# A change to a kernel

A Trainium2 kernel in raw Bass. Each change is traced through the code before it is run; then its result is given, and at the end why.

## The inputs

From the reference program:

~~~python
D_MODEL = 1024
BATCH = 1
SEQ = 1024
DEPTH = 1
CHUNK = 64
HEAD_DIM = 64
RWKV_WIDTH = D_MODEL // 2
RWKV_HEADS = RWKV_WIDTH // HEAD_DIM
ATTN_WIDTH = D_MODEL - RWKV_WIDTH
ATTN_HEADS = ATTN_WIDTH // HEAD_DIM
KV_HEADS = 2
GQA_GROUP = ATTN_HEADS // KV_HEADS
KV_WIDTH = KV_HEADS * HEAD_DIM
WINDOW = 128
WINDOW_CHUNKS = WINDOW // CHUNK
DECAY_LORA = 64
AAA_LORA = 64
GATE_LORA = 128
D_FF = -(-8 * D_MODEL // (3 * 256)) * 256
NORM_EPS = 1e-6
GN_EPS = 64e-5
L2_EPS = 1e-12
NEG_INF = -1e30
RWKV_IN_WIDTH = 3 * RWKV_WIDTH + DECAY_LORA + AAA_LORA + GATE_LORA
IN_WIDTH = RWKV_IN_WIDTH + ATTN_WIDTH + 2 * KV_WIDTH
kernel_name = "hybrid_rwkv7_swa_sink_alibi_block"
_drawn_inputs = setup_inputs
def setup_inputs(seed: int = 0) -> dict:
    key = jax.random.key(seed)
    ks = jax.random.split(key, 24)
    nrm = lambda k, shape, s: jax.random.normal(k, shape, jnp.float32) * s
    L = DEPTH
    return {
        "x": nrm(ks[0], (BATCH, SEQ, D_MODEL), 1.0),
        "norm_mix_g": 1.0 + nrm(ks[1], (L, D_MODEL), 0.02),
        "w_in": nrm(ks[2], (L, D_MODEL, IN_WIDTH), D_MODEL ** -0.5),
        "mu_shift": jax.random.uniform(ks[3], (L, RWKV_IN_WIDTH), jnp.float32),
        "w0": nrm(ks[4], (L, RWKV_WIDTH), 0.5),
        "w_up": nrm(ks[5], (L, DECAY_LORA, RWKV_WIDTH), DECAY_LORA ** -0.5),
        "a0": nrm(ks[6], (L, RWKV_WIDTH), 0.5),
        "a_up": nrm(ks[7], (L, AAA_LORA, RWKV_WIDTH), AAA_LORA ** -0.5),
        "g_up": nrm(ks[8], (L, GATE_LORA, RWKV_WIDTH), GATE_LORA ** -0.5),
        "k_k": 0.85 + nrm(ks[9], (L, RWKV_WIDTH), 0.05),
        "k_a": 1.0 + nrm(ks[10], (L, RWKV_WIDTH), 0.05),
        "r_k": nrm(ks[11], (L, RWKV_HEADS, HEAD_DIM), 0.1),
        "gn_g": 1.0 + nrm(ks[12], (L, RWKV_WIDTH), 0.02),
        "gn_b": nrm(ks[13], (L, RWKV_WIDTH), 0.02),
        "sinks": nrm(ks[14], (L, ATTN_HEADS), 1.0),
        "w_out": nrm(ks[15], (L, D_MODEL, D_MODEL), D_MODEL ** -0.5),
        "norm_ffn_g": 1.0 + nrm(ks[16], (L, D_MODEL), 0.02),
        "w_gate_up": nrm(ks[17], (L, D_MODEL, 2 * D_FF), D_MODEL ** -0.5),
        "w_down": nrm(ks[18], (L, D_FF, D_MODEL), D_FF ** -0.5),
        "norm_final_g": 1.0 + nrm(ks[19], (D_MODEL,), 0.02),
    }
def setup_inputs(seed=0):
    import zlib
    import numpy as np
    out = dict(_drawn_inputs(seed))
    spreads = {}
    factors = {'norm_mix_g': 3.053,
     'k_k': 36.311,
     'gn_g': 21.847,
     'gn_b': 21.98,
     'sinks': 25.272,
     'norm_ffn_g': 4.128,
     'norm_final_g': 8.056}
    for name, (base, spread) in spreads.items():
        noise = np.random.default_rng([zlib.crc32(name.encode()), seed]).standard_normal(out[name].shape)
        drawn = base * np.exp(spread * noise) if base else spread * noise
        out[name] = __import__('jax').numpy.asarray(drawn.astype(out[name].dtype))
    for name, factor in factors.items():
        out[name] = (out[name] * factor).astype(out[name].dtype)
    return out
~~~

## The kernel

This version passes the check below. Parts that the changes do not touch are left out, as marked.

~~~python
from contextlib import ExitStack
import numpy as np
import concourse.bass as bass
from concourse import mybir
ALU = mybir.AluOpType
ACT = mybir.ActivationFunctionType
AX_X = mybir.AxisListType.X
F32 = mybir.dt.float32
F32R = mybir.dt.float32r
U32 = mybir.dt.uint32
P = 128
T = 1024
D = 1024
NT = T // P
KD = D // P
HD = 64
H = 8
NP = H // 2
# ... lines 19 to 22 left out
FF = 2816
HALF = 512
GROUPS = [6, 8, 8]
PLAIN = 2
PAIRS = FF // P - PLAIN
BAND = 192
DECAY = float(np.exp(-0.5))
# ... lines 30 to 35 left out
R_MU, R_A0, R_KK, R_KA, R_RK, R_GG, R_GB, R_N1, R_N2, R_END = np.cumsum(
    [0, NRW, NP, NP, NP, NP, NP, NP, KD, KD]).tolist()
# ... lines 38 to 62 left out
def hybrid_block(nc, x_t, par_in, w_in, w0, w_up, a_up, g_up, sinks, w_out, w_gate_up, w_down, norm_final_g,
                 consts, bias_in, out):
    root = ExitStack()
    def sem(name):
        return root.enter_context(nc.semaphore(name))
    BASE = (nc.sbuf_base + 31) // 32 * 32
    K = 1024
    def at(name, kb, shape, dt=F32):
        return nc.alloc_sbuf_tensor_at(name, shape, dt, offset=BASE + int(kb * K))
# ... lines 72 to 74 left out
    x_dram = nc.dram_tensor("x1_scratch", (P, KD, T), F32, kind="Internal").ap()
    h_dram = nc.dram_tensor("hid_scratch", (FF // P, P, T), F32, kind="Internal").ap()
    d_i = nc.dram_tensor("inv_scratch", (64 * (16 * P + 16),), F32, kind="Internal").ap()
    with root:
# ... lines 79 to 112 left out
            def result(self, eng, job, t):
                b = self.bank_of[job]
                eng.wait_ge(full[b], self.before(job, t) + 1)
                return bank[b]
            def emptied(self, eng, job, t):
                eng.wait_ge(free[self.bank_of[job]], self.before(job, t) + 1)
            def read(self, ins, job):
                ins.then_inc(free[self.bank_of[job]], 1)
        class Order:
            def __init__(self, eng, name):
                self.eng, self.sem, self.n, self.turn, self.per = eng, sem(name), 0, 0, 0
            def __call__(self, ins):
                ins.then_inc(self.sem, 1)
                self.n += 1
                self.eng.wait_ge(self.sem, self.turn + self.n)
            def tile(self, t, per):
                assert self.per in (0, per) and (not self.per or self.n == self.origin + per)
                if not self.per:
                    self.origin, self.per = self.n, per
                self.turn, self.n = t * per, self.origin
            def leave(self, tiles):
                assert self.n == self.origin + self.per
                self.n, self.turn, self.per = self.origin + self.per * tiles, 0, 0
        cst = at("cst", 0, [P, C_END])
        par = at("par", 7.0625, [P, R_END])
# ... lines 138 to 185 left out
        S, Sn = at("S", 142, [P, NP, P]), at("Sn", 144, [P, NP, P])
# ... lines 187 to 192 left out
        LA, LV, LM, LY = (at(n, kb, [64, w]) for n, kb, w in (("LA", 197, 320), ("LV", 198.5, 320), ("LM", 200, 512),
# ... lines 194 to 196 left out
        x1 = at("x1", 72, [P, KD, T])
        RING2 = 104
        x1hi, x1lo = at("x1hi", 128, [P, KD, T], F32R), at("x1lo", 160, [P, KD, T], F32R)
        xsq = at("xsq", 192, [P, 2, T])
# ... lines 201 to 207 stand in the diff
        sum1, sum2, land_c = at("sum1", 100, [P, HALF]), at("sum2", 102, [P, HALF]), at("land_c", 100, [P, 2, HALF])
        raw_a = at("raw_a", 104, [P, 4, HALF])
        strips = at("strips", 128, [P, 4, 2, HALF])
        raw_b = at("raw_b", 160, [P, 4, 2, HALF])[:, :, 1, :]
        p1 = [strips[:, i, 1, :] for i in range(2)]
        p5, sum4 = (strips[:, i, 1, :] for i in (2, 3))
# ... lines 214 to 226 left out
        class Layer:
# ... lines 228 to 235 left out
            def load(self, sp, s, turn, tile, rows=0, first=False):
                if not first:
                    sp.wait_ge(self.ring.lo_ready, 2 * turn + (2 * self.t0 + s - 1))
                sp.dma_start(self.ring.raw[:, s, 0:self.kt, :],
                             self.view[bass.ds(tile, 1), :, rows:rows + self.kt, :].rearrange("o p k c -> (o p) k c")
                             ).then_inc(self.ring.landed[s], 16)
            def split_hi(self, act, s, turn, first=False):
                act.wait_ge(self.ring.landed[s], 16 * turn + (16 * self.t0 + 16))
                if isinstance(turn, int) and turn == self.first and self.follows is not None:
                    self.follows.J.result(act, f"{s}1", turn - 1)
                elif isinstance(turn, int) and turn == 0 and self.prev is not None:
                    self.prev.J.result(act, f"{s}1", self.prev.n - 1)
                elif not first:
                    act.wait_ge(full[self.J.bank_of[f"{s}1"]], self.J.before(f"{s}1", turn))
                act.activation(self.ring.hi[:, s, 0:self.kt, :], self.ring.raw[:, s, 0:self.kt, :], ACT.Copy
                               ).then_inc(self.ring.hi_ready, 1)
            def split_lo(self, dve, s, turn):
                dve.wait_ge(self.ring.hi_ready, 2 * turn + (2 * self.t0 + s + 1))
                dve.tensor_tensor(self.ring.lo[:, s, 0:self.kt, :], self.ring.raw[:, s, 0:self.kt, :],
                                  self.ring.hi[:, s, 0:self.kt, :].bitcast(F32), ALU.subtract
                                  ).then_inc(self.ring.lo_ready, 1)
# ... lines 257 to 273 left out
            def some(self, pe, s, half, turn, ahi, alo, ks, low, high, ready):
                if low == 0:
                    pe.wait_ge(self.ring.lo_ready, 2 * turn + (2 * self.t0 + s + 1))
                    self.J.claim(pe, f"{s}{half}", turn)
                c = slice(half * HALF, half * HALF + HALF)
                for n in range(low, high):
                    if s == half == 0:
                        ready(n)
                    for i, (wpart, apart) in enumerate(((self.ring.hi, ahi), (self.ring.hi, alo), (self.ring.lo, ahi))):
                        mm = pe.matmul(bank[self.J.bank_of[f"{s}{half}"]][:, :], wpart[:, s, ks[n], :], apart[:, ks[n], c],
                                       start=n == 0 and i == 0, stop=n == len(ks) - 1 and i == 2)
                if high == len(ks):
                    self.J.done(mm, f"{s}{half}")
# ... lines 287 to 297 left out
        ring1, ring2 = Ring("ring1", RING1), Ring("ring2", RING2)
# ... lines 299 to 391 left out
        def stage1_vector(dve):
            dve.memset(small[:, 32:33], EPS).then_inc(s_c0, 1)
            dve.wait_ge(s_par, 16)
            def low(k):
                dve.wait_ge(s_hh, k + 1)
                dve.scalar_tensor_tensor(hlo[:, k, :], xin[:, k, :], par[:, R_N1 + k:R_N1 + k + 1],
                                         hhi[:, k, :].bitcast(F32), ALU.mult, ALU.subtract).then_inc(s_hl, 1)
# ... lines 399 to 427 left out
                dve.tensor_scalar(dg[:, t, :], ident, small[:, 16 + t:17 + t], None, ALU.mult).then_inc(s_dg, 1)
            for n in range(2):
# ... lines 430 to 436 stand in the diff
        s_zd = sem("s_zd")
        s_rnx, s_tm, s_gm = sem("s4_rnx"), sem("s4_tm"), sem("s4_gm")
        s_sqr, s_nrm, s_root, s_rn, s_prod = (sem(f"s4_{n}") for n in ("sq", "nrm", "root", "rn", "prod"))
# ... lines 440 to 606 left out
        def stage2_tensor(pe):
# ... lines 608 to 616 left out
            def sums(p):
                if p == 0:
                    VT.claim(pe, "ss", 0)
                pe.wait_ge(s_sqr, p + 1)
                for t in range(NT):
                    mm = pe.matmul(bank[7][:, 8 * t + 2 * p:8 * t + 2 * p + 2], sq[:, t * P:(t + 1) * P],
                                   cst[:, C_PAIR:C_PAIR + 2], start=t == 0 and p == 0, stop=t == NT - 1 and p == NP - 1,
                                   skip_group_check=True)
                mm.then_inc(s_ssp, 1) if p < NP - 1 else VT.done(mm, "ss")
# ... lines 626 to 637 left out
            def last_turns(turn, s, half):
# ... lines 639 to 644 left out
                elif 6 <= n <= 9:
                    if n == 6:
                        pe.wait_ge(s_wd, 1)
                        pe.wait_ge(s_wup, 32)
                        pe.wait_ge(s_z2, 4)
                    decay(2 * n - 12, 2 * n - 11)
            for turn in range(nsh, NIN // 2):
# ... lines 652 to 658 stand in the diff
                 [(f"sc{p}", p) for p in range(NP)] + [("rn", 0), ("g", 7), ("bs", 1)])
# ... lines 660 to 676 left out
        def stage3_gpsimd(pool):
# ... lines 678 to 894 left out
        class Plan:
# ... lines 896 to 907 left out
            def result(self, eng, job, t):
                b, n = self.at[job, t]
                eng.wait_ge(full[b], n + 1)
                return bank[b]
            def bank(self, job, t):
                return bank[self.at[job, t][0]]
            def emptied(self, eng, job, t):
                b, n = self.at[job, t]
                eng.wait_ge(free[b], n + 1)
            def read(self, ins, job, t):
                ins.then_inc(free[self.at[job, t][0]], 1)
        def plan_cum(t):
            return [("cum0", t, 1), ("cum1", t, 7)] if t < NT else []
        def plan_next(t):
            return ([("bt", t, 0), ("kt", t, 3)] if t < NT - 1 else []) + (
                [("k2", t, 1), ("k3", t, 7)] if t < NT else [])
# ... lines 924 to 933 stand in the diff
            order5 += [("R", t, 0), ("O", t, 5), ("U", t, 2)]
            order5 += ([("S", t, 3)] if t < NT - 1 else []) + plan_k(t + 1) + plan_next(t + 1) + plan_b(t + 2)
        C = Plan(order5 + [("ot", NT - 1, 7)])
        OUT = Layer(ring2, w_out, KD, KD // 2)
        s_m, s_mlo, s_xr = sem("s_mhi"), sem("s_mlo"), sem("s_xr")
# ... lines 939 to 1244 left out
        def stage5_vector(dve):
# ... lines 1246 to 1332 left out
            for t in range(NT):
# ... lines 1334 to 1354 left out
                if not last:
# ... lines 1356 to 1358 left out
                    for e in range(2):
                        r = slice(HD * e, HD * e + HD)
                        ins = dve.tensor_tensor(Sn[r, :, r], b[r, :].rearrange("p (a n) -> p a n", a=NP)[:, :, r],
# ... lines 1362 to 1369 left out
                ins = dve.tensor_tensor(oc[:, :, :], o, mean.unsqueeze(2).to_broadcast([P, H, HD]), ALU.subtract)
# ... lines 1371 to 1382 left out
        s_x1, s_xsq, s_x1hi, s_x1lo, s_acc, s_dg2 = (sem(f"s6_{n}") for n in ("x1", "xsq", "x1hi", "x1lo", "acc", "diag"))
        N2 = Jobs([("col", 4), ("rs0", 4), ("rs1", 5)])
        N2.end(1)
        def layer_of(b):
# ... lines 1387 to 1392 stand in the diff
            C.result(sp, "y21", NT - 1)
            for s in range(2):
                OUT.load(sp, s, 0, s, first=True)
            C.result(sp, "U", NT - 1)
            sp.dma_start(x1[:, 4:8, :], x_t[:, 4:8, :]).then_inc(s_xr, 16)
            for s in range(2):
                OUT.load(sp, s, 1, 2 + s)
            for k in range(KD):
                s = k % 2
                if k + 4 < KD:
                    OUT.load(sp, s, (k + 4) // 2, k + 4)
# ... lines 1404 to 1410 stand in the diff
                    OUT.products(pe, s, turn, mhi, mlo)
        def norm2_tensor(pe):
# ... lines 1413 to 1428 left out
            return between
        def stage6_scalar(act):
# ... lines 1431 to 1436 stand in the diff
                act.wait_ge(s_mlo, KD)
                act.activation(x1hi[:, k, :], x1[:, k, :], ACT.Copy, scale=par[:, R_N2 + k:R_N2 + k + 1]).then_inc(s_x1hi, 1)
# ... lines 1439 to 1448 stand in the diff
                b = N2.result(act, f"rs{half}", 0)
                N2.read(act.activation(rsb2[:, half * HALF:(half + 1) * HALF], b[:, :], ACT.Copy), f"rs{half}")
        def stage6_vector(dve):
# ... lines 1452 to 1459 left out
            for k in range(KD):
# ... lines 1461 to 1464 left out
                for half in range(2):
# ... lines 1466 to 1469 left out
                    dve.sem_inc(s_x1, 1)
                if k >= 2:
                    add_squares(k - 1)
                dve.wait_ge(s_x1hi, k + 1)
# ... lines 1474 to 1493 stand in the diff
        gu_order, slot, place, parts = [], {}, {}, {}
        for i, j in enumerate(("p1", "p6", "p5", "p2", "p7", "p3", "p4")):
# ... lines 1496 to 1506 left out
        for n in range(PAIRS):
# ... lines 1508 to 1518 stand in the diff
            if (j, n) in parts:
                eng.wait_ge(s_part, parts[j, n] + 1)
            else:
                V.result(eng, CHAIN[j], n)
        def raw_tiles(n):
            return raw_b if n % 2 else raw_a
# ... lines 1525 to 1528 left out
        def landing(f):
            g = group_of(f)
# ... lines 1531 to 1537 stand in the diff
            return sum(landing(g)[0] == i for g in range(f))
        def stage7_sync(sp):
            for s in range(2):
                GUC.load(sp, s, 1, 1 + s * FF // P)
            def load(n):
                for s in range(2):
                    f = n + PLAIN
                    sp.dma_start(raw_tiles(n)[:, 2 * s:2 * s + 2, :],
                                 w_gate_up[f + s * FF // P, :, :, :].rearrange("p (a k) c -> p a (k c)", a=2)
                                 ).then_inc(s_raw[n % 2], 16)
# ... lines 1548 to 1559 stand in the diff
            spill(0)
            GUC.J.result(sp, "11", 1)
            load(1)
            spill(1)
            for n in range(PAIRS):
                sp.wait_ge(s_alo, place["p4", n] + 1)
                if n + 2 < PAIRS:
# ... lines 1567 to 1578 stand in the diff
            for k in range(KD - 1):
                sp.dma_start(x1[:, k, :], x_dram[:, k, :]).then_inc(s_xr2[k // 4], 16)
            spill(PAIRS - 1 + PLAIN)
            sp.wait_ge(s_hl7, GROUPS[0])
# ... lines 1583 to 1649 stand in the diff
                if j in ("p1", "p2", "p4"):
                    act.wait_ge(s_raw[n % 2], 32 * (n // 2) + 32)
                else:
                    act.wait_ge(s_sums, 4 * n + {"p5": 1, "p6": 2, "p7": 3, "p3": 4}[j])
                if n == 0:
                    act.wait_ge(s_tlo, 4)
                act.activation(ahi[:, slot[j], :], weight_part(j, n), ACT.Copy).then_inc(s_ahi, 1)
            def hidden_high(f):
                g = group_of(f)
                i, src = landing(f)
                if g == 0:
# ... lines 1661 to 1680 stand in the diff
                high(j, 0)
            def keep_p1(n):
# ... lines 1683 to 1685 left out
                act.activation(p1[n % 2], V.bank("X", n)[:, :], ACT.Copy).then_inc(s_p1, 1)
# ... lines 1687 to 1689 left out
            for n in range(PAIRS):
                more = n + 1 < PAIRS
# ... lines 1692 to 1710 stand in the diff
                    high("p3", n + 1)
# ... lines 1712 to 1715 left out
                if more:
                    if n + 2 < PAIRS:
                        high("p1", n + 2)
                    high("p4", n + 1)
                else:
# ... lines 1721 to 1737 stand in the diff
            def gate(f):
                for half, c in enumerate((lows, highs)):
                    b = GUC.J.result(dve, f"0{half}", f)
                    if f:
                        dve.wait_ge(s_sil, 2 * f - 1 + half)
                    GUC.J.read(dve.tensor_tensor(gat[half][:, :], b[:, :], rsb2[:, c], ALU.mult), f"0{half}")
# ... lines 1744 to 1760 stand in the diff
                                  ).then_inc(s_alo, 1)
            def hidden_low(f):
                g = group_of(f)
                dve.wait_ge(s_hh7, f + 1)
                hi, lo = (m[:, f - first_of[g], :].rearrange("p (a n) -> p a n", a=2) for m in HID[g])
# ... lines 1766 to 1785 stand in the diff
                dve.wait_ge(s_sil, 2 * f)
                dve.tensor_tensor(gat[1][:, :], y, p1[n % 2], ALU.add).then_inc(s_u2, 1)
# ... lines 1788 to 1795 stand in the diff
                V.emptied(dve, "X", n)
                dve.sem_inc(s_gat, 1)
                if more:
                    low("p5", n + 1)
# ... lines 1800 to 1828 stand in the diff
                    hidden_low(4)
                    hidden_low(5)
# ... lines 1831 to 1856 stand in the diff
            for s in range(2):
                GUC.products(pe, s, 1, x1hi, x1lo)
# ... lines 1859 to 1892 left out
            for gi, layer in enumerate(DN):
# ... lines 1894 to 1909 stand in the diff
                first_half_tensor(pe, 4 * s)
                DN[-1].products(pe, s, DN[-1].n - 1, *HID[-1])
        s_gf, s_sq8, s_sum, s_rms, s_inv, s_fa, s_fb, s_out = (
            sem(f"s8_{n}") for n in ("gain", "sq", "sum", "rms", "inv", "fin_a", "fin_b", "out"))
        FA = Jobs([(f"{n}", 4 + n) for n in range(4)])
# ... lines 1915 to 1929 stand in the diff
        def first_half_vector(dve, t0):
# ... lines 1931 to 1935 left out
        def stage8_sync(sp):
            DN[-2].J.result(sp, "11", DN[-2].n - 1)
            sp.dma_start(gfin[:, :], norm_final_g.unsqueeze(0).to_broadcast([P, D])).then_inc(s_gf, 16)
            for t in range(NT):
                sp.wait_ge(s_fa, t + 1)
                sp.wait_ge(s_fb, t + 1)
# ... lines 1942 to 1950 stand in the diff
        def stage8_scalar(act):
# ... lines 1952 to 1971 left out
        def stage8_vector(dve):
            for n in range(2):
# ... lines 1974 to 1979 left out
                for t in range(4 * n, 4 * n + 4):
# ... lines 1981 to 1984 left out
                    dve.sem_inc(s_fb, 1)
        with nc.Block() as block:
            @block.sync
            def _(sp):
                for stage in (stage1_sync, stage2_sync, stage3_sync, stage5_sync, stage6_sync, stage7_sync, stage8_sync):
# ... lines 1990 to 1996 stand in the diff
                for stage in (stage1_tensor, stage2_tensor, stage3_tensor, stage5_tensor, stage6_tensor, stage7_tensor,
# ... lines 1998 to 2009 left out
def by_tiles(w):
    rows, cols = w.shape
    return np.ascontiguousarray(w.reshape(rows // P, P, cols // P, P).transpose(2, 1, 0, 3))
def packed(inputs):
    a = {name: np.asarray(v) for name, v in inputs.items()}
    rows = [a[n][0].reshape(-1, P) for n in ("mu_shift", "a0", "k_k", "k_a", "r_k", "gn_g", "gn_b", "norm_mix_g",
# ... lines 2016 to 2022 left out
def kernel(**inputs):
# ... lines 2024 to 2028 left out
    given.update(consts=constants(), alibi=alibi())
    for name, a in given.items():
        arrays[f"in_{name}"] = a
        args.append(nc.dram_tensor(f"in_{name}", a.shape, mybir.dt.from_np(a.dtype), kind="ExternalInput").ap())
    args.append(nc.dram_tensor("out_0", (1, T, D), F32, kind="ExternalOutput").ap())
# ... lines 2034 to 2036 left out
~~~

## The check

Each version is built for the chip and then run in the instruction-level simulator with its race detector on. The run must end, and the outputs must be finite and agree with the reference within bounds. A version can fail by a data race, a semaphore race, a deadlock, NaN or inf, wrong values, a read of memory that it has not written, or a refusal by the build. The simulator fills memory that was never written with NaN and refuses most reads of bytes that still belong to an earlier tile.

## Change 1, to the kernel above

~~~diff
--- before.py
+++ after.py
@@ -201,7 +201,8 @@
         dg2 = at("dg2", 192, [P, NT, P])
         rsb2 = at("rsb2", 200, [P, T])
         rms2 = small[:, 48:56]
-        sil, hid, land = at("sil", 192, [P, T]), at("hid", 196, [P, T]), at("land", 192, [P, 3, T])
+        sil, land = at("sil", 192, [P, T]), at("land", 192, [P, 2, T])
+        hid = [at("hid0", 124, [P, T]), at("hid1", 196, [P, T])]
         gat = [at("gat0", 5.0625, [P, HALF]), at("gat1", 204, [P, HALF])]
         thi, tlo = at("thi", 8, [P, 4, 4, HALF], F32R), at("tlo", 40, [P, 4, 4, HALF], F32R)
         ahi, alo = at("ahi", 72, [P, 7, HALF], F32R), at("alo", 86, [P, 7, HALF], F32R)
@@ -430,7 +431,7 @@
                 b = JR.result(dve, f"rs{n}", 0)
                 JR.read(dve.tensor_copy(rsb[:, n * HALF:(n + 1) * HALF], b[:, :]), f"rs{n}")
             JR.emptied(dve, "rs1", 0)
-        s_shift, s_praw, s_att, s_z2, s_ks = sem("s_shift"), sem("s_praw"), sem("s_att"), sem("s_z2"), sem("s_ks")
+        s_shift, s_att, s_z2, s_ks = sem("s_shift"), sem("s_att"), sem("s_z2"), sem("s_ks")
         s_wd, s_gd, s_ssp = sem("s_wd"), sem("s_gd"), sem("s_ssp")
         s_aup, s_wup, s_gup, s_sgo, s_vd = sem("s_aup"), sem("s_wup"), sem("s_gup"), sem("s_sgo"), sem("s_vd")
         s_sgd = [sem("s_sgd0"), sem("s_sgd1")]
@@ -652,7 +653,7 @@
                 for s in range(2):
                     IN.products(pe, s, turn, hhi, hlo, after=lambda half: last_turns(turn, s, half))
         s_bias, s_snk, s_zp = sem("s_bias"), sem("s_snk"), sem("s_zp")
-        s_q, s_st, s_sc, s_mx, s_pe, s_pn, s_pv = (sem(f"s3_{n}") for n in ("q", "v", "sc", "mx", "exp", "norm", "pv"))
+        s_q, s_st, s_mx, s_pe, s_pn, s_pv = (sem(f"s3_{n}") for n in ("q", "v", "mx", "exp", "norm", "pv"))
         B = Jobs([(f"a{n}", (4 + n) % 8) for n in range(8)])
         B.end(1)
         A = Jobs([(f"pt{p}", 4 + p % 2) for p in range(NP)] + [("pv", 6)],
@@ -924,10 +925,10 @@
         def plan_k(t):
             return [("k0", t, 4), ("k1", t, 6)] if t < NT else []
         def plan_b(t):
-            return [("b0", t, 4), ("b1", t, 6), ("b2", t, 1), ("b3", t, 7)] if t < NT else []
+            return [("b0", t, 4), ("b1", t, 6), ("b2", t, 2), ("b3", t, 5)] if t < NT else []
         order5 = plan_cum(0) + plan_b(0) + plan_cum(1) + plan_k(0) + plan_next(0) + plan_b(1)
         for t in range(NT):
-            order5 += [("xa0", t, 2), ("xa1", t, 5), ("t10", t, 0), ("t11", t, 6), ("y10", t, 4), ("y11", t, 5)]
+            order5 += [("xa0", t, 1), ("xa1", t, 7), ("t10", t, 0), ("t11", t, 6), ("y10", t, 4), ("y11", t, 5)]
             order5 += [("ot", t - 1, 7)] if t else []
             order5 += [("x10", t, 2), ("x11", t, 3)] + plan_cum(t + 2)
             order5 += [("t20", t, 0), ("t21", t, 6), ("y20", t, 4), ("y21", t, 5)]
@@ -1387,6 +1388,20 @@
             return OUT if b < KD else following[0]
         def turn_of(b):
             return b % KD // 2
+        def moved_high(act, i, n, strip):
+            act.wait_ge(s_tb, n)
+            act.activation(thi[:, i, :, :], strip, ACT.Copy).then_inc(s_thi, 1)
+        def moved_low(dve, i, n, strip):
+            dve.wait_ge(s_thi, n)
+            dve.tensor_tensor(tlo[:, i, :, :], strip, thi[:, i, :, :].bitcast(F32), ALU.subtract).then_inc(s_tlo, 1)
+        def block_sums(dve, k0, k1):
+            a, b = x1[:, k0:k1, 0:HALF], x1[:, k0:k1, HALF:T]
+            c, d = x1[:, 4 + k0:4 + k1, 0:HALF], x1[:, 4 + k0:4 + k1, HALF:T]
+            dve.wait_ge(s_xscale, 4 + k1)
+            dve.tensor_tensor(b, d, b, ALU.subtract).then_inc(s_tb, 1)
+            dve.tensor_tensor(d, d, a, ALU.subtract).then_inc(s_tb, 1)
+            dve.wait_ge(s_tb, 6 if k0 else 3)
+            dve.tensor_tensor(c, c, d, ALU.subtract).then_inc(s_tb, 1)
         def stage6_sync(sp):
             C.result(sp, "b3", NT - 1)
             sp.dma_start(x1[:, 0:4, :], x_t[:, 0:4, :]).then_inc(s_xr, 16)
@@ -1404,7 +1419,7 @@
                 elif k + 4 < KD + 2:
                     GUC.load(sp, s, 0, s * FF // P)
                 sp.wait_ge(s_x1, 2 * k + 2)
-                sp.dma_start(x_dram[:, k, :], x1[:, k, :]).then_inc(s_xs[k // 4], 16)
+                sp.dma_start(x_dram[:, k, :], x1[:, k, :]).then_inc(s_xs[k], 16)
         def stage6_tensor(pe):
             for turn in range(1, OUT.n):
                 for s in range(2):
@@ -1431,6 +1446,10 @@
             act.wait_ge(s_mix, NT)
             for n in range(4, KD):
                 mix_high(act, n)
+            def scaled(k):
+                act.wait_ge(s_xs[k], 16)
+                act.wait_ge(s_x1lo, k + 1)
+                act.activation(x1[:, k, :], x1[:, k, :], ACT.Copy, scale=par[:, R_N2 + k:R_N2 + k + 1]).then_inc(s_xscale, 1)
             for k in range(KD):
                 layer_of(k + 2).split_hi(act, k % 2, turn_of(k + 2))
                 act.wait_ge(s_x1, 2 * k + 2)
@@ -1439,10 +1458,12 @@
                 if k >= 2:
                     act.wait_ge(s_acc, k - 1)
                 act.activation(xsq[:, k % 2, :], x1[:, k, :], ACT.Square).then_inc(s_xsq, 1)
-            for k in range(KD):
-                act.wait_ge(s_xs[k // 4], 64)
-                act.wait_ge(s_x1lo, k + 1)
-                act.activation(x1[:, k, :], x1[:, k, :], ACT.Copy, scale=par[:, R_N2 + k:R_N2 + k + 1]).then_inc(s_xscale, 1)
+                if k >= 2:
+                    scaled(k - 2)
+            scaled(KD - 2)
+            OUT.J.result(act, "11", OUT.n - 1)
+            moved_high(act, 1, 1, x1[:, 0:4, 0:HALF])
+            scaled(KD - 1)
             b = N2.result(act, "col", 0)
             N2.read(act.activation(rms2, b[:, 0:NT], ACT.Sqrt, bias=small[:, 32:33], scale=1.0 / D), "col")
             for half in range(2):
@@ -1474,20 +1495,28 @@
                 dve.scalar_tensor_tensor(x1lo[:, k, :], x1[:, k, :], par[:, R_N2 + k:R_N2 + k + 1],
                                          x1hi[:, k, :].bitcast(F32), ALU.mult, ALU.subtract).then_inc(s_x1lo, 1)
             add_squares(KD - 1)
+            dve.wait_ge(s_xscale, 4)
+            dve.tensor_tensor(x1[:, 0:4, 0:HALF], x1[:, 0:4, HALF:T], x1[:, 0:4, 0:HALF], ALU.subtract).then_inc(s_tb, 1)
+            dve.wait_ge(s_tb, 1)
+            block_sums(dve, 0, 3)
+            moved_low(dve, 1, 1, x1[:, 0:4, 0:HALF])
             N2.emptied(dve, "col", 0)
             dve.reciprocal(rms2, rms2).then_inc(s_dg2, 1)
             dve.wait_ge(s_dg2, 1)
             dve.wait_ge(s_acc, KD - 1)
             for t in range(NT):
                 dve.tensor_scalar(dg2[:, t, :], ident, rms2[:, t:t + 1], None, ALU.mult).then_inc(s_dg2, 1)
-        s_gat, s_sil, s_hida, s_hidb, s_spill, s_hh7, s_hl7 = (
-            sem(f"s7_{n}") for n in ("gat", "sil", "hid_a", "hid_b", "spill", "hh", "hl"))
-        s_xs, s_xscale, s_tb, s_thi, s_tlo = [sem("s7_x1spill0"), sem("s7_x1spill1")], sem("s7_x1scaled"), sem("s7_tb"), sem(
-            "s7_thi"), sem("s7_tlo")
+            block_sums(dve, 3, 4)
+        s_gat, s_sil, s_hida, s_hidb, s_hh7, s_hl7 = (
+            sem(f"s7_{n}") for n in ("gat", "sil", "hid_a", "hid_b", "hh", "hl"))
+        s_spill = [sem("s7_spill0"), sem("s7_spill1")]
+        s_xs, s_xscale = [sem(f"s7_x1spill{i}") for i in range(KD)], sem("s7_x1scaled")
+        s_tb, s_thi, s_tlo = (sem(f"s7_{n}") for n in ("tb", "thi", "tlo"))
         s_raw, s_sums, s_ahi, s_alo, s_part = [sem("s7_raw0"), sem("s7_raw1")], sem("s7_sums"), sem("s7_ahi"), sem(
             "s7_alo"), sem("s7_part")
-        s_p1, s_p5, s_u2, s_u3, s_c22 = (sem(f"s7_{n}") for n in ("p1", "p5", "u2", "u3", "c22"))
-        s_land = [sem(f"s7_land{i}") for i in range(6)]
+        s_p1, s_p5, s_u2, s_u3 = (sem(f"s7_{n}") for n in ("p1", "p5", "u2", "u3"))
+        s_c22, s_added = sem("s7_c22"), sem("s7_added")
+        s_land = [sem(f"s7_land{i}") for i in range(5)]
         s_xr2 = [sem("s7_x1back0"), sem("s7_x1back1")]
         GUC = Layer(ring2, w_gate_up, KD, PLAIN, prev=OUT)
         following = {0: GUC}
@@ -1508,11 +1537,18 @@
             gu_order += [(name, n, b + 4 * (n % 2 == 0)) for b, name in enumerate(("X", "Y", "Z"))]
         V = Plan(gu_order)
         CHAIN = {"p1": "X", "p2": "X", "p6": "Y", "p7": "Y", "p4": "Y", "p5": "Z", "p3": "Z"}
-        DN, f0 = [], 0
-        for gi, G in enumerate(GROUPS):
-            DN.append(Layer(ring2, w_down, G, KD // 2, banks=(0, 1, 2, 3) if gi else (4, 5, 6, 7), prev=DN[-1] if gi else GUC))
+        DN0 = Layer(ring2, w_down, GROUPS[0], 1, banks=(4, 5, 6, 7), prev=GUC)
+        DN = [Layer(ring2, w_down, GROUPS[0], KD // 2 - 1, DN0)]
+        for G in GROUPS[1:]:
+            DN.append(Layer(ring2, w_down, G, KD // 2, prev=DN[-1]))
         first_of = [sum(GROUPS[:gi]) for gi in range(len(GROUPS) + 1)]
         HID = [(mhi, mlo), (x1hi, x1lo), (mhi, mlo)]
+        def hid_of(f):
+            return hid[1] if f < PLAIN else hid[f % 2]
+        def down(gi, turn):
+            return DN0 if gi == turn == 0 else DN[gi]
+        def spilled(eng, f):
+            eng.wait_ge(s_spill[f % 2], 16 * (f // 2) + 16)
         def group_of(f):
             return next(gi for gi in range(len(GROUPS)) if f < first_of[gi + 1])
         def product_done(eng, j, n):
@@ -1531,7 +1567,7 @@
             if g == 0:
                 i = f % 3
                 return i, (land_c[:, :, :] if i == 2 else raw_b[:, 2 * i:2 * i + 2, :])
-            i = (f - first_of[1]) % 3
+            i = (f - first_of[1]) % 2
             return 3 + i, land[:, i, :].rearrange("p (a n) -> p a n", a=2)
         def landed_before(f):
             i = landing(f)[0]
@@ -1548,12 +1584,12 @@
             def spill(f):
                 sp.wait_ge(s_hida, f + 1)
                 sp.wait_ge(s_hidb, f + 1)
-                sp.dma_start(h_dram[f, :, :], hid[:, :]).then_inc(s_spill, 16)
+                sp.dma_start(h_dram[f, :, :], hid_of(f)[:, :]).then_inc(s_spill[f % 2], 16)
             def land_hidden(f):
                 i, dst = landing(f)
-                sp.wait_ge(s_spill, 16 * f + 16)
+                spilled(sp, f)
                 if landed_before(f):
-                    sp.wait_ge(s_hl7, f - 2)
+                    sp.wait_ge(s_hl7, f - (2 if group_of(f) == 0 else 1))
                 sp.dma_start(dst, h_dram[f, :, :].rearrange("p (a n) -> p a n", a=2)).then_inc(s_land[i], 16)
             sp.wait_ge(ring2.lo_ready, 2 * (GUC.t0 + 1) + 2)
             load(0)
@@ -1567,12 +1603,12 @@
                     load(n + 2)
                 elif n + 1 < PAIRS:
                     for s in range(2):
-                        DN[0].load(sp, s, 0, s, rows=0)
-                else:
+                        DN0.load(sp, s, 0, s, rows=0)
+                if n:
+                    spill(n - 1 + PLAIN)
+                if n + 1 == PAIRS:
                     for f in range(3):
                         land_hidden(f)
-                if n:
-                    spill(n - 1 + PLAIN)
             for f in range(3, GROUPS[0]):
                 land_hidden(f)
             V.result(sp, "Y", PAIRS - 1)
@@ -1583,67 +1619,24 @@
             sp.dma_start(x1[:, KD - 1, :], x_dram[:, KD - 1, :]).then_inc(s_xr2[1], 16)
             for gi, layer in enumerate(DN):
                 more = gi + 1 < len(DN)
-                for turn in range(layer.n):
+                for turn in range(KD // 2):
                     for s in range(2):
-                        if turn + 1 < layer.n:
+                        if turn + 1 < KD // 2:
                             layer.load(sp, s, turn + 1, 2 * (turn + 1) + s, rows=first_of[gi])
                         elif more:
                             DN[gi + 1].load(sp, s, 0, s, rows=first_of[gi + 1])
                     if more:
                         f = first_of[gi + 1]
                         if gi == 0 and turn == 0:
-                            sp.wait_ge(s_spill, 16 * FF // P)
-                        for i in range(2 * turn + 3 if turn else 0, min(2 * turn + 5, GROUPS[gi + 1])):
+                            spilled(sp, FF // P - 1)
+                        for i in range(2 * turn + 2 if turn else 0, min(2 * turn + 4, GROUPS[gi + 1])):
                             land_hidden(f + i)
-        def stage7_gpsimd(pool):
-            a, b, c, d = x1[:, 0:4, 0:HALF], x1[:, 0:4, HALF:T], x1[:, 4:8, 0:HALF], x1[:, 4:8, HALF:T]
-            pool.wait_ge(s_xscale, 4)
-            pool.tensor_tensor(a, b, a, ALU.subtract).then_inc(s_tb, 1)
-            pool.wait_ge(s_xscale, KD)
-            pool.wait_ge(s_tb, 1)
-            pool.tensor_tensor(b, d, b, ALU.subtract).then_inc(s_tb, 1)
-            pool.wait_ge(s_tb, 2)
-            pool.tensor_tensor(d, d, a, ALU.subtract).then_inc(s_tb, 1)
-            pool.wait_ge(s_tb, 3)
-            pool.tensor_tensor(c, c, d, ALU.subtract).then_inc(s_tb, 1)
-            def sums(n):
-                r = raw_tiles(n)
-                pool.wait_ge(s_raw[n % 2], 32 * (n // 2) + 32)
-                if n:
-                    pool.wait_ge(s_alo, place["p3", n - 1] + 1)
-                else:
-                    pool.wait_ge(s_tlo, 4)
-                pool.tensor_tensor(sum1[:, :], r[:, 2, :], r[:, 3, :], ALU.add).then_inc(s_sums, 1)
-                pool.wait_ge(s_sums, 4 * n + 1)
-                pool.tensor_tensor(sum2[:, :], sum1[:, :], r[:, 0, :], ALU.subtract).then_inc(s_sums, 1)
-                pool.tensor_tensor(r[:, 2, :], r[:, 0, :], r[:, 2, :], ALU.subtract).then_inc(s_sums, 1)
-                if n == 0:
-                    GUC.J.result(pool, "11", 1)
-                pool.wait_ge(s_sums, 4 * n + 2)
-                pool.tensor_tensor(sum4, r[:, 1, :], sum2[:, :], ALU.subtract).then_inc(s_sums, 1)
-            high = slice(HALF, T)
-            sums(0)
-            sums(1)
-            for n in range(PAIRS):
-                pool.wait_ge(s_u3, n + 1)
-                pool.wait_ge(s_p5, n + 1)
-                pool.tensor_tensor(hid[:, high], hid[:, high], p5, ALU.add).then_inc(s_c22, 1)
-                pool.wait_ge(s_c22, 2 * n + 1)
-                pool.tensor_tensor(hid[:, high], hid[:, high], rsb2[:, high], ALU.mult).then_inc(s_c22, 1)
-                pool.wait_ge(s_c22, 2 * n + 2)
-                pool.wait_ge(s_sil, 2 * (n + PLAIN) + 2)
-                pool.tensor_tensor(hid[:, high], hid[:, high], sil[:, high], ALU.mult).then_inc(s_hidb, 1)
-                if n + 2 < PAIRS:
-                    sums(n + 2)
         def stage7_scalar(act):
             def silu(f, half):
                 act.wait_ge(s_gat, 2 * f + half + 1)
                 if f:
                     act.wait_ge(s_hidb if half else s_hida, f)
                 act.activation(sil[:, half * HALF:(half + 1) * HALF], gat[half][:, :], ACT.Silu).then_inc(s_sil, 1)
-            def moved_high(i, n, strip):
-                act.wait_ge(s_tb, n)
-                act.activation(thi[:, i, :, :], strip, ACT.Copy).then_inc(s_thi, 1)
             def high(j, n):
                 if n:
                     product_done(act, j, n - 1)
@@ -1661,20 +1654,19 @@
                     product_done(act, ("p6", "p5", "p7")[f // 2], PAIRS - 1)
                 elif f == first_of[1]:
                     act.wait_ge(s_hl7, GROUPS[0])
-                    act.wait_ge(s_spill, 16 * FF // P)
+                    spilled(act, FF // P - 1)
                 elif f == first_of[2]:
                     DN[0].J.result(act, "11", DN[0].n - 1)
                 act.wait_ge(s_land[i], 16 * landed_before(f) + 16)
                 act.activation(HID[g][0][:, f - first_of[g], :].rearrange("p (a n) -> p a n", a=2), src, ACT.Copy
                                ).then_inc(s_hh7, 1)
+            moved_high(act, 0, 6, x1[:, 4:8, HALF:T])
             for half in range(2):
                 silu(0, half)
             GUC.split_hi(act, 0, 1)
-            moved_high(1, 1, x1[:, 0:4, 0:HALF])
-            moved_high(2, 2, x1[:, 0:4, HALF:T])
+            moved_high(act, 2, 5, x1[:, 0:4, HALF:T])
             GUC.split_hi(act, 1, 1)
-            moved_high(0, 3, x1[:, 4:8, HALF:T])
-            moved_high(3, 4, x1[:, 4:8, 0:HALF])
+            moved_high(act, 3, 7, x1[:, 4:8, 0:HALF])
             for half in range(2):
                 silu(1, half)
             for j in ("p1", "p6", "p5", "p2", "p7", "p3"):
@@ -1692,19 +1684,19 @@
                 if more:
                     high("p6", n + 1)
                 else:
-                    DN[0].split_hi(act, 0, 0)
+                    DN0.split_hi(act, 0, 0)
                     hidden_high(0)
                     hidden_high(1)
                 product_done(act, "p5", n)
                 if n:
-                    act.wait_ge(s_c22, 2 * n - 1)
+                    act.wait_ge(s_c22, n)
                 act.activation(p5, V.bank("Z", n)[:, :], ACT.Copy).then_inc(s_p5, 1)
                 if more:
                     high("p5", n + 1)
                     high("p2", n + 1)
                 else:
                     hidden_high(2)
-                    DN[0].split_hi(act, 1, 0)
+                    DN0.split_hi(act, 1, 0)
                 silu(n + PLAIN, 0)
                 if more:
                     high("p7", n + 1)
@@ -1721,17 +1713,16 @@
                     hidden_high(4)
                     hidden_high(5)
             for gi, layer in enumerate(DN):
-                for turn in range(layer.n):
+                for turn in range(KD // 2):
                     if gi + 1 < len(DN):
                         for i in range(2 * turn, 2 * turn + 2):
                             hidden_high(first_of[gi + 1] + i)
                     for s in range(2):
-                        if turn + 1 < layer.n:
+                        if turn + 1 < KD // 2:
                             layer.split_hi(act, s, turn + 1)
                         elif gi + 1 < len(DN):
                             DN[gi + 1].split_hi(act, s, 0)
         def stage7_vector(dve):
-            order = Order(dve, "gu_order")
             N2.emptied(dve, "rs0", 0)
             N2.emptied(dve, "rs1", 0)
             lows, highs = slice(0, HALF), slice(HALF, T)
@@ -1744,17 +1735,25 @@
                     GUC.J.emptied(dve, f"0{half}", f)
                     dve.sem_inc(s_gat, 1)
             def up_(f):
+                if f:
+                    spilled(dve, f - 1)
                 for half, c in enumerate((lows, highs)):
                     b = GUC.J.result(dve, f"1{half}", f)
-                    if f:
-                        dve.wait_ge(s_spill, 16 * f)
-                    GUC.J.read(dve.tensor_tensor(hid[:, c], b[:, :], rsb2[:, c], ALU.mult), f"1{half}")
+                    dve.wait_ge(s_sil, 2 * f + half + 1)
+                    GUC.J.read(dve.tensor_tensor(hid_of(f)[:, c], b[:, :], sil[:, c], ALU.mult), f"1{half}")
                     GUC.J.emptied(dve, f"1{half}", f)
-                    dve.wait_ge(s_sil, 2 * f + half + 1)
-                    dve.tensor_tensor(hid[:, c], hid[:, c], sil[:, c], ALU.mult).then_inc(s_hidb if half else s_hida, 1)
-            def moved_low(i, n, strip):
-                dve.wait_ge(s_thi, n)
-                dve.tensor_tensor(tlo[:, i, :, :], strip, thi[:, i, :, :].bitcast(F32), ALU.subtract).then_inc(s_tlo, 1)
+                    dve.sem_inc(s_hidb if half else s_hida, 1)
+            def sums(n, second):
+                r = raw_tiles(n)
+                dve.wait_ge(s_raw[n % 2], 32 * (n // 2) + 32)
+                if second:
+                    dve.tensor_tensor(r[:, 2, :], r[:, 0, :], r[:, 2, :], ALU.subtract).then_inc(s_sums, 1)
+                    dve.tensor_tensor(sum4, r[:, 1, :], sum2[:, :], ALU.subtract).then_inc(s_sums, 1)
+                else:
+                    dve.tensor_tensor(sum1[:, :], r[:, 2, :], r[:, 3, :], ALU.add).then_inc(s_sums, 1)
+                    dve.wait_ge(s_sums, 4 * n + 1)
+                    dve.tensor_tensor(sum2[:, :], sum1[:, :], r[:, 0, :], ALU.subtract).then_inc(s_sums, 1)
+                    dve.wait_ge(s_sums, 4 * n + 2)
             def low(j, n):
                 dve.wait_ge(s_ahi, place[j, n] + 1)
                 dve.tensor_tensor(alo[:, slot[j], :], weight_part(j, n), ahi[:, slot[j], :].bitcast(F32), ALU.subtract
@@ -1766,20 +1765,25 @@
                 dve.tensor_tensor(lo, landing(f)[1], hi.bitcast(F32), ALU.subtract).then_inc(s_hl7, 1)
             gate(0)
             GUC.split_lo(dve, 0, 1)
-            moved_low(1, 1, x1[:, 0:4, 0:HALF])
-            moved_low(2, 2, x1[:, 0:4, HALF:T])
+            moved_low(dve, 0, 2, x1[:, 4:8, HALF:T])
             up_(0)
+            moved_low(dve, 2, 3, x1[:, 0:4, HALF:T])
             GUC.split_lo(dve, 1, 1)
-            moved_low(0, 3, x1[:, 4:8, HALF:T])
-            moved_low(3, 4, x1[:, 4:8, 0:HALF])
+            moved_low(dve, 3, 4, x1[:, 4:8, 0:HALF])
+            dve.wait_ge(s_tlo, 4)
+            sums(0, False)
             gate(1)
-            for j in ("p1", "p6", "p5", "p2", "p7"):
+            for j in ("p1", "p6", "p5", "p2"):
                 low(j, 0)
             up_(1)
+            sums(0, True)
+            low("p7", 0)
             low("p3", 0)
             low("p1", 1)
+            sums(1, False)
             for n in range(PAIRS):
                 f, more = n + PLAIN, n + 1 < PAIRS
+                h = hid_of(f)
                 x, y, z = (V.bank(name, n)[:, :] for name in ("X", "Y", "Z"))
                 product_done(dve, "p6", n)
                 dve.wait_ge(s_p1, n + 1)
@@ -1788,8 +1792,9 @@
                 low("p4", n)
                 if more:
                     low("p6", n + 1)
+                    sums(n + 1, True)
                 else:
-                    DN[0].split_lo(dve, 0, 0)
+                    DN0.split_lo(dve, 0, 0)
                     hidden_low(0)
                 product_done(dve, "p2", n)
                 V.read(dve.tensor_tensor(gat[0][:, :], x, rsb2[:, lows], ALU.mult), "X", n)
@@ -1800,29 +1805,38 @@
                 else:
                     hidden_low(1)
                 product_done(dve, "p7", n)
-                dve.wait_ge(s_spill, 16 * f)
-                dve.tensor_tensor(hid[:, highs], y, p1[n % 2], ALU.add).then_inc(s_u3, 1)
+                if f > PLAIN:
+                    spilled(dve, f - 2)
+                dve.tensor_tensor(h[:, highs], y, p1[n % 2], ALU.add).then_inc(s_u3, 1)
                 if more:
                     low("p2", n + 1)
-                else:
+                dve.wait_ge(s_u3, n + 1)
+                dve.wait_ge(s_p5, n + 1)
+                dve.tensor_tensor(h[:, highs], h[:, highs], p5, ALU.add).then_inc(s_c22, 1)
+                if not more:
                     hidden_low(2)
                 product_done(dve, "p3", n)
                 dve.wait_ge(s_u2, n + 1)
                 V.read(dve.tensor_tensor(gat[1][:, :], z, gat[1][:, :], ALU.add), "Z", n)
+                if more:
+                    low("p7", n + 1)
                 V.emptied(dve, "Z", n)
                 dve.tensor_tensor(gat[1][:, :], gat[1][:, :], rsb2[:, highs], ALU.mult).then_inc(s_gat, 1)
                 if more:
-                    low("p7", n + 1)
                     low("p3", n + 1)
                 else:
-                    DN[0].split_lo(dve, 1, 0)
+                    spilled(dve, f - 1)
+                    DN0.split_lo(dve, 1, 0)
                     hidden_low(3)
+                if n + 2 < PAIRS:
+                    sums(n + 2, False)
                 product_done(dve, "p4", n)
-                V.read(dve.tensor_tensor(hid[:, lows], y, p1[n % 2], ALU.add), "Y", n)
+                V.read(dve.tensor_tensor(h[:, lows], y, p1[n % 2], ALU.add), "Y", n)
+                dve.wait_ge(s_sil, 2 * f + 2)
+                dve.wait_ge(s_c22, n + 1)
+                dve.tensor_tensor(h[:, highs], h[:, highs], sil[:, highs], ALU.mult).then_inc(s_hidb, 1)
                 V.emptied(dve, "Y", n)
-                order(dve.tensor_tensor(hid[:, lows], hid[:, lows], rsb2[:, lows], ALU.mult))
-                dve.wait_ge(s_sil, 2 * f + 1)
-                dve.tensor_tensor(hid[:, lows], hid[:, lows], sil[:, lows], ALU.mult).then_inc(s_hida, 1)
+                dve.tensor_tensor(h[:, lows], h[:, lows], sil[:, lows], ALU.mult).then_inc(s_hida, 1)
                 if n + 2 < PAIRS:
                     low("p1", n + 2)
                 elif not more:
@@ -1831,26 +1845,30 @@
             def add(layer, s, turn):
                 for half in range(2):
                     b = layer.J.result(dve, f"{s}{half}", turn)
-                    v = x1[:, 2 * turn + s, half * HALF:(half + 1) * HALF]
-                    layer.J.read(dve.tensor_tensor(v, b[:, :], v, ALU.add), f"{s}{half}")
-            for gi, layer in enumerate(DN):
+                    c = slice(half * HALF, (half + 1) * HALF)
+                    v, tmp = x1[:, 2 * turn + s, c], gat[half][:, :]
+                    layer.J.read(dve.tensor_tensor(tmp, b[:, :], rsb2[:, c], ALU.mult), f"{s}{half}")
+                    layer.J.emptied(dve, f"{s}{half}", turn)
+                    ins = dve.tensor_tensor(v, tmp, v, ALU.add)
+                    ins.then_inc(s_added, 1)
+            for gi in range(len(DN)):
                 last = gi + 1 == len(DN)
-                for turn in range(layer.n):
+                for turn in range(KD // 2):
+                    layer = down(gi, turn)
                     if not last:
                         for i in range(2 * turn, 2 * turn + 2):
                             hidden_low(first_of[gi + 1] + i)
                     if gi == 0 and turn % 2 == 0:
                         dve.wait_ge(s_xr2[turn // 2], 64)
                     for s in range(2):
-                        if turn + 1 < layer.n:
-                            layer.split_lo(dve, s, turn + 1)
+                        if turn + 1 < KD // 2:
+                            DN[gi].split_lo(dve, s, turn + 1)
                         elif last:
                             first_half_vector(dve, 4 * s)
                         else:
                             DN[gi + 1].split_lo(dve, s, 0)
                         if gi:
-                            for half in range(2):
-                                DN[gi - 1].J.emptied(dve, f"{s}{half}", turn)
+                            dve.wait_ge(s_added, 2 * KD * (gi - 1) + 4 * turn + 2 * s + 2)
                         add(layer, s, turn)
         def stage7_tensor(pe):
             GUC.products_late(pe, 0, x1hi, x1lo, lambda k: pe.wait_ge(s_x1lo, k + 1), norm2_tensor(pe))
@@ -1894,16 +1912,15 @@
                 hi, lo = HID[gi]
                 def ready(k):
                     pe.wait_ge(s_hl7, first_of[gi] + k + 1)
-                last = gi + 1 == len(DN)
                 if gi == 0:
                     for k in range(layer.kt):
                         for s in range(2):
                             for half in range(2):
-                                layer.some(pe, s, half, 0, hi, lo, range(layer.kt), k, k + 1, ready)
+                                DN0.some(pe, s, half, 0, hi, lo, range(layer.kt), k, k + 1, ready)
                 else:
                     for s in range(2):
                         layer.products(pe, s, 0, hi, lo, ready if s == 0 else None)
-                for turn in range(1, layer.n - last):
+                for turn in range(1, KD // 2 - (gi + 1 == len(DN))):
                     for s in range(2):
                         layer.products(pe, s, turn, hi, lo)
             for s in range(2):
@@ -1915,15 +1932,12 @@
         FA.end(2)
         FB = Jobs([(f"{n}", (4 + n) % 8) for n in range(NT)])
         FB.end(1)
-        DNL = DN[-1]
         def by_tokens(pe, b, g, t):
             for k in range(4):
                 mm = pe.transpose(b[:, k * P:(k + 1) * P], x1[:, 4 * g + k, t * P:(t + 1) * P], ident)
             return mm
         def first_half_tensor(pe, t0):
-            for s in range(2):
-                for h in range(2):
-                    DNL.J.emptied(pe, f"{s}{h}", 1)
+            pe.wait_ge(s_added, 2 * KD * (len(GROUPS) - 1) + KD)
             for n in range(4):
                 b = FA.claim(pe, f"{n}", t0 // 4)
                 FA.done(by_tokens(pe, b, 0, t0 + n), f"{n}")
@@ -1942,9 +1956,7 @@
                 sp.dma_start(out[0, t * P:(t + 1) * P, :], fin[:, t, :]).then_inc(s_out, 16)
             sp.wait_ge(s_out, 16 * NT)
         def stage8_tensor(pe):
-            for s in range(2):
-                for h in range(2):
-                    DNL.J.emptied(pe, f"{s}{h}", DNL.n - 1)
+            pe.wait_ge(s_added, 2 * KD * len(GROUPS))
             for t in range(NT):
                 b = FB.claim(pe, f"{t}", 0)
                 FB.done(by_tokens(pe, b, 1, t), f"{t}")
@@ -1990,7 +2002,7 @@
                     stage(sp)
             @block.gpsimd
             def _(pool):
-                for stage in (stage2_gpsimd, stage3_gpsimd, stage5_gpsimd, stage7_gpsimd):
+                for stage in (stage2_gpsimd, stage3_gpsimd, stage5_gpsimd):
                     stage(pool)
             @block.tensor
             def _(pe):
~~~

### Trace

1. The hunks in order.
- Addresses: `hid` becomes two buffers (124 KiB and 196 KiB), and `land` has two slots (192 to 200).
- Semaphores: `s_praw` and `s_sc` go.
- Stage 5 banks: b2/b3 move to 2/5, xa0/xa1 to 1/7.
- Stage 6: helpers `moved_high`, `moved_low`, `block_sums`; one `s_xs` per k; `scaled` moves into the loop; DVE does the block sums.
- Semaphore list: two `s_spill`, eight `s_xs`, new `s_added`, five `s_land`.
- Layers: `DN0` on banks 4-7 with one turn, and `DN[0]` with three more turns.
- Stage 7 sync: order of spills and landings.
- Stage 7 gpsimd is removed; its sums and hid work go to DVE.
- `rsb2` is applied after the down product, in `add`, through `gat`.
- Stage 7/8 tensor: waits on `s_added`.

2. Semaphore budget. Added: six `s_xs`, one `s_spill`, `s_added`. Removed: `s_praw`, `s_sc`, the "gu_order" semaphore, one `s_land`. Net +4; the total is not printed.

3. Stage 5 banks. Order per t is O(5), U(2), then k2(1), k3(7), then b2(2), b3(5), then xa0(1), xa1(7). `Plan` recomputes `self.at[job, t]`, so every result, read and claim follows the map. The matmul order lies in lines left out.

4. `scaled(k)`. It overwrites `x1[:, k, :]`. Readers are the spill (`s_xs[k]` at 16), the DVE low part (`s_x1lo` at k+1), and ACT's own Copy and Square, issued earlier: DVE gives `s_x1lo` after its wait on `s_x1hi`, which covers the Copy, and it gives what ACT waits for in `s_acc` (for k=7 in `s_tb`) after its wait on `s_xsq`, which covers the Square. At k=2, `scaled(0)` needs SP's spill 0, behind SP's load of tile 4, which ACT's own `split_hi` of tile 4 needed already. No cycle.

5. `s_tb` counts. The first subtract gives 1. `block_sums(0,3)` waits `s_xscale` 7, then gives 2 (b), 3 (d), waits 3, gives 4 (c). `block_sums(3,4)` waits 8, gives 5, 6, waits 6, gives 7. ACT waits 1 for a, 6 for all of d, 5 for all of b, 7 for c. All match. ACT reaches `scaled(6)` before its wait on OUT, so DVE's wait on 7 is met.

6. `thi` order. ACT writes strips 1, 0, 2, 3, and DVE waits 1, 2, 3, 4 for 1, 0, 2, 3. Is the early strip 1 safe over 8 to 40 KiB? `OUT.J.result(act, "11", OUT.n - 1)` comes first, and TensorE matmuls complete in program order, as the Trainium skill (TensorE) states; so the last mix product is done. The address of `mhi` is left out.

7. `hid0` at 124 to 128 KiB. Ring 2 starts at 104; raw, hi and lo at 8 KiB each would put `lo[:, 1]` at 124. The first write is f=2, after `up_(1)` has waited for GUC "11" turn 1. At n=19 `DN0.split_lo(dve, 1, 0)` reuses it after `spilled(dve, f - 1)`, f-1=20, the last even tile. Closed.

8. Spill counts. f=1: `spilled(0)`, `s_spill[0]` ≥ 16, since both plain tiles use `hid[1]`. f=3: `spilled(1)`, `s_spill[1]` ≥ 16. f=4: `spilled(2)`, `s_spill[0]` ≥ 32. f=21: `spilled(19)`, 16·9+16 = 160. Can two spills of one parity be in flight? Spill 2 needs hidden tile 2, which DVE makes after waiting for spill 0; later ones are chained by f-2. No.

9. Sums on DVE. Increments are sum1 at 4n+1, sum2 at 4n+2, r2 at 4n+3, sum4 at 4n+4; ACT waits p5:1, p6:2, p7:3, p3:4. RAW of sum1 and sum2 is covered by waits on 4n+1 and 4n+2. `sums(n+2, False)` overwrites sum1/sum2 after `low("p5", n+1)` and `low("p6", n+1)`, which waited for ACT. `sums(n+1, True)` rewrites sum4 after `low("p3", n)`. The first sum1 write follows `dve.wait_ge(s_tlo, 4)`; the first sum4 write follows `up_(1)`, so the part of x1hi under sum4 is no longer read.

10. Order of highs and lows. DVE: p1, p6, p5, p2, p7, p3, p1(1), then p4(n), p6, p5, p2, p7, p3, p1(n+2). ACT's printed calls have the same order, so `place` agrees. High p7(0) waits for `sums(0, True)`, which follows `up_(1)`; `up_(1)` needs silu(1), issued by ACT before. No cycle.

11. Chain arithmetic on h. `s_u3` n+1 and `s_p5` n+1 precede the p5 add; `s_c22` n+1 precedes the product with sil; ACT rewrites p5 after `s_c22` n. Lows: `V.emptied(dve, "Y", n)` waits for the add that feeds the product with sil. The missing `rsb2` factor is per token, constant over partitions, so scaling the down product is equal; `add` multiplies every group by it. `land` now ends at 200, so rsb2 (200 to 204) is kept. Where `gfin` lies is left out.

12. Landings. Group 0 waits `s_hl7` f-2, three slots. Later groups wait f-1 with two: f=8 needs 7, i.e. hidden_low(6) done. SP at turn 0 lands 6 to 9; DVE does 6 and 7 at the start of turn 0. Turn 1 lands 10, 11; turn 2 lands 12, 13. f=14 waits 13, met. Indices are 3 and 4, and `s_land` has five. Slot 0 overlaps sil and slot 1 `hid[1]`; `spilled(sp, 21)` covers both.

13. `s_added`. 16 per group. Group gi, turn, s waits 16(gi-1)+4turn+2s+2, exactly the matching tile's adds. `first_half_tensor` waits 32+8=40, rows 0 to 3; stage 8 waits 48. `gat` RAW is closed by `layer.J.emptied`; its reuse is closed by the other half's `layer.J.emptied`, whose multiply comes after the add that read it, and the ACT readers ended before `s_sil` 2f+2.

14. `DN0` and `DN[0]`. `Layer(ring2, w_down, GROUPS[0], KD // 2 - 1, DN0)` passes DN0 fifth. Loads, splits and products use turns 1 to 3 on DN[0], and the turn 0 add takes DN0 through `down`. `split_hi` has the branch `turn == self.first and self.follows is not None`, which waits on `follows.J` at turn 0: the existing form for a continued layer. Does `DN[0].n - 1` mean turn 3? `DN[1].split_hi(act, s, 0)` waits on `self.prev.n - 1`, and `hidden_high(14)` on `DN[0].n - 1`. If `n` were the bare count 3, both would wait for turn 2 and ring hi or mhi could be overwritten under turn 3. The constructor is left out; the change of `range(layer.n)` to `range(KD // 2)` keeps the question open. No printed line shows the count to be bare.

15. Last DVE waits at n=19. SP issues spill(20) before `land_hidden(0)`, so `hidden_low(0)`, through ACT's landing wait, is served, and `spilled(dve, 20)` too. Without that reordering SP would still not block, since tile 20 is finished in n=18.

16. Weighing. All printed counts, buffers and orders close. The riskiest new access is the write of `hid0` over ring 2's lo, closed by `up_(1)` at the front and `spilled(dve, f - 1)` at the back. The residue is the meaning of `DN[0].n`, which would be a data race, and the unseen stage 5 order. The forecast is a pass, with a data race as the main alternative.

Verdict before the run: it passes the check (chance of passing: 66 in 100).

### Result

The version passed the check. It also gave the right result on a Trainium2 chip.

## Why change 1 passed

A near version failed with a data race:

~~~text
RaceCondition: Single-core race (core 0)
READ(x1_117) without proper synchronization with prior op WRITE(x1_117) which is DVE instruction #1270, but this READ is only synchronized with DVE instructions through #1269.
Prior Instruction I-12303 : DVE TensorTensor wait:S[bank_free3]>=58 out=[dt.float32@x1_117_set+7680:[[8192, 128], [1, 512]]] in=[dt.float32@gat1_128_set:[[512, 128], [1, 512]], dt.float32@x1_117_set+7680:[[8192, 128], [1, 512]]] op=AluOpType.add  update:S[s7_added]++1
[cut]
~~~

From that version to this one:

~~~diff
--- before.py
+++ after.py
@@ -1933,5 +1933,4 @@
         FB = Jobs([(f"{n}", (4 + n) % 8) for n in range(NT)])
         FB.end(1)
-        DNL = DN[-1]
         def by_tokens(pe, b, g, t):
             for k in range(4):
@@ -1939,7 +1938,5 @@
             return mm
         def first_half_tensor(pe, t0):
-            for s in range(2):
-                for h in range(2):
-                    DNL.J.emptied(pe, f"{s}{h}", 1)
+            pe.wait_ge(s_added, 2 * KD * (len(GROUPS) - 1) + KD)
             for n in range(4):
                 b = FA.claim(pe, f"{n}", t0 // 4)
@@ -1960,7 +1957,5 @@
             sp.wait_ge(s_out, 16 * NT)
         def stage8_tensor(pe):
-            for s in range(2):
-                for h in range(2):
-                    DNL.J.emptied(pe, f"{s}{h}", DNL.n - 1)
+            pe.wait_ge(s_added, 2 * KD * len(GROUPS))
             for t in range(NT):
                 b = FB.claim(pe, f"{t}", 0)
~~~

The easiest break was the moment when TensorE may transpose `x1`. In `add`, the bank is now released by `layer.J.read` on the multiply into `tmp`; the write of `x1` is a second DVE instruction, `ins`, which signals only `s_added`. A freed bank therefore no longer means a written row.

The near version kept `DNL.J.emptied`. Its message names a DVE add with `update:S[s7_added]++1`, output at element 7680 = 7·1024 + 512, so row 7, second half: the last add. That add itself waits `bank_free3`>=58, the release by the multiply before it. The reader is cut off; it is likely a transpose in `stage8_tensor`, since `by_tokens` with g = 1 reads row 7, "only synchronized with DVE instructions through #1269".

The passing lines wait on `s_added`. Each group makes 8·2 = 16 adds, so `stage8_tensor` waits 48, all of them, and `first_half_tensor` waits 32 + 8 = 40, rows 0 to 3 of the last group. The early wait was weaker than the new one too, but the printed order left no unordered read there: `first_half_tensor(pe, 0)` reads only columns 0 to 511, whose row 3 add precedes the last releasing multiply on DVE, and the call with 4 comes after `DN[-1].products` of turn 3, which needs a `split_lo` that DVE issues after the adds of row 3.

Before the change the releasing instruction was itself the add into `x1`, so `emptied` covered the data. The deciding rule, that a wait on a compute instruction's increment covers that instruction and the compute before it on its engine, not what comes after, comes from the message and the code.

The trace in hindsight. The forecast was right. Step 13 decided it: 16 adds a group, waits of 40 and 48, recounted and correct. It did not say why the bank release had stopped covering `x1`, and step 16 named `hid0` as the riskiest access instead. Step 3 rested on the left-out matmul order, step 6 on the address of `mhi`, step 7 on an assumed ring layout, step 14 on the left-out `Layer` constructor. The pass settles for the simulator that `DN[0].n` and the stage 5 order cause no reported race, and that the semaphores and the `gfin` placement are accepted; the chip's right result is a separate run that agrees.

To carry over. When one instruction that both read a PSUM bank and wrote the result is split in two, check every wait on the bank's release: a consumer of the result must be ordered after the second instruction, for example by a wait on its own increment, or on that of a later compute instruction of the same engine.
